# A change to a kernel

A Trainium2 kernel in raw Bass. Each change is traced through the code before it is run; then its result is given, and at the end why.

## The inputs

From the reference program:

~~~python
D_MODEL = 2048
BATCH = 1
SEQ = 256
DEPTH = 1
CTX_LEN = 256
GRID_W = 64
HEAD_DIM = 128
ATT_W = (3 * D_MODEL) // 4
N_Q_HEADS = ATT_W // HEAD_DIM
N_KV_HEADS = 4
Q_PER_KV = N_Q_HEADS // N_KV_HEADS
KV_W = N_KV_HEADS * HEAD_DIM
FNET_W = D_MODEL // 4
N_FNET_GROUPS = 4
FNET_GROUP = FNET_W // N_FNET_GROUPS
ROPE_THETA = 10000.0
ROPE_AXIS_DIM = HEAD_DIM // 2
ROPE_NFREQ = ROPE_AXIS_DIM // 2
Q_BLOCK = 128
EPS = 1e-6
OFF_Q = 0
OFF_K = OFF_Q + ATT_W
OFF_V = OFF_K + KV_W
OFF_ZA = OFF_V + KV_W
OFF_UB = OFF_ZA + ATT_W
OFF_ZB = OFF_UB + FNET_W
OFF_GA = OFF_ZB + FNET_W
OFF_GB = OFF_GA + D_MODEL
IN_W = OFF_GB + D_MODEL
R_ZA = 0
R_UB = OFF_UB - OFF_ZA
R_ZB = OFF_ZB - OFF_ZA
R_GA = OFF_GA - OFF_ZA
R_GB = OFF_GB - OFF_ZA
DEPTH_2 = 2
N_MIXERS = 2
N_SSD_LAYERS = (DEPTH_2 + 1) // 2
N_DSA_LAYERS = DEPTH_2 // 2
DN_ALPHA = (2.0 * DEPTH_2) ** 0.25
DN_BETA = (8.0 * DEPTH_2) ** -0.25
LN_EPS = 1e-5
RMS_EPS = 1e-6
SSD_EXPAND = 2
SSD_D_INNER = SSD_EXPAND * D_MODEL
def setup_inputs(seed=0):
    out = dict(first_inputs(seed))
    for name, value in second_inputs(seed + 1).items():
        if name != "x":
            out[name + "_2"] = value
    return out
def setup_inputs(seed=0):
    import zlib
    import numpy as np
    out = dict(_drawn_inputs(seed))
    spreads = {}
    factors = {'ctx': 3.193,
     'b_ada': 7.295,
     'norm_g': 8.0,
     'q_norm_g': 8.0,
     'k_norm_g': 8.0,
     'final_g': 4.876,
     'ssd_conv_b_2': 5.303,
     'ssd_d_skip_2': 25.742,
     'ssd_norm_g_2': 7.802,
     'dsa_q_norm_g_2': 8.0,
     'dsa_kv_norm_g_2': 8.0}
    for name, (base, spread) in spreads.items():
        noise = np.random.default_rng([zlib.crc32(name.encode()), seed]).standard_normal(out[name].shape)
        drawn = base * np.exp(spread * noise) if base else spread * noise
        out[name] = __import__('jax').numpy.asarray(drawn.astype(out[name].dtype))
    for name, factor in factors.items():
        out[name] = (out[name] * factor).astype(out[name].dtype)
    return out
~~~

## The kernel

This version passes the check below. Parts that the changes do not touch are left out, as marked.

~~~python
from contextlib import ExitStack
import numpy as np
import concourse.bass as bass
from concourse import mybir
F32 = mybir.dt.float32
F32R = mybir.dt.float32r
ALU = mybir.AluOpType
ACT = mybir.ActivationFunctionType
AX_X = mybir.AxisListType.X
ds = bass.ds
P = 128
L = 256
TT = L // P
D = 2048
KD = D // P
# ... lines 16 to 21 stand in the diff
COL_Q, COL_K, COL_V, COL_ZA, COL_UB, COL_ZB, COL_GA, COL_GB = 0, 1536, 2048, 2560, 4096, 4608, 5120, 7168
G, R, HD, NS = 8, 8, 64, 128
# ... lines 24 to 40 left out
T_TX = T_ROPE
# ... lines 42 to 53 left out
LO = 8192
# ... lines 55 to 115 left out
def build(nc, a, out, acs_dram):
    TILES = tile_list()
    NU = 2 * len(TILES)
    FIRST = {}
# ... lines 120 to 147 left out
    def ready(seg, b=0):
        per = 2 * (1 + max(t[2] for t in TILES if t[0] == seg))
        return 2 * FIRST[seg] + per + per * b
    with ExitStack() as ctx:
# ... lines 152 to 167 left out
        gatedf = nc.alloc_sbuf_tensor_at("gatedf", [P, 2 * 32 * L], F32, offset=at)
# ... lines 169 to 172 left out
        side = nc.alloc_sbuf_tensor_at("side", [P, 4096], F32, offset=at)
# ... lines 174 to 180 left out
        t1 = nc.alloc_sbuf_tensor_at("t1", [P, 256], F32, offset=at)
# ... lines 182 to 184 left out
        sm = nc.alloc_sbuf_tensor_at("sm", [P, 96], F32, offset=at)
# ... lines 186 to 188 left out
        tx = tables[:, T_TX:T_TX + 1792]
        ps = ctx.enter_context(nc.psum_tensor("ps", [P, 8, 512], F32))
# ... lines 191 to 193 left out
        units_used = sem("units_used")
        act_freed = sem("act_freed")
# ... lines 196 to 241 left out
        def each(engine, turns, body):
            body(0)
            if turns > 1:
                with engine.Fori(1, turns) as i:
                    body(i)
        def last_apart(engine, seg, turns, body):
            after = max(n for n, t in enumerate(TILES) if t[0] == seg) + 1
# ... lines 249 to 268 left out
        S = {n: sem(n) for n in names}
        block = ctx.enter_context(nc.Block())
        @block.sync
        def _(sp):
# ... lines 273 to 278 left out
            def segment(seg, per, nblocks):
                n0 = FIRST[seg]
                def two(i):
                    for k in range(2):
                        for j in range(per):
                            load(n0 + k * per + j, 2 * i + k, i, 2 * per)
                each(sp, nblocks // 2, two)
# ... lines 286 to 313 left out
        def _(e):
# ... lines 315 to 323 left out
            def splits(u0, n, i=0, step=0):
                for u in range(u0, u0 + n):
                    if u < NU:
                        split(u, i, step)
            def fixed():
                e.wait_ge(S["small_loaded"], 16 * 13)
            def segment(seg, per, nblocks, epilogue):
                u0 = 2 * FIRST[seg]
                def two(i):
                    for k in range(2):
                        splits(u0 + (k * per * 2) + 4, 2 * per, i, 4 * per)
                        epilogue(2 * i + k, k)
                last_apart(e, seg, nblocks // 2, two)
# ... lines 337 to 376 left out
            for n in range(4):
                splits(4 + 4 * n, 4)
                src = x[:, n, :] if n < 2 else side[:, (n - 2) * D:(n - 1) * D]
# ... lines 380 to 385 left out
            for n in range(4):
                src = x[:, n, :] if n < 2 else side[:, (n - 2) * D:(n - 1) * D]
# ... lines 388 to 397 left out
            for n in range(8):
                r, q = (gated if n % 2 else act), n // 2
                o = SPARE + (n % 2) * 1024
# ... lines 401 to 406 stand in the diff
                splits(u0 + 8 * b + 4, 8)
                e.wait_ge(units_used, ready("in", b))
                if b in (0, 2, 3, 4):
                    for tt in range(4 if b == 0 else 2):
                        bank = tt if b == 0 else (0 if b % 2 == 0 else 2) + tt
# ... lines 412 to 417 left out
                elif b == 1:
                    for tt in range(4):
                        e.activation(gatedf[:, LO2 + 2048 + tt * 512:LO2 + 2560 + tt * 512], ps[:, 4 + tt, :],
                                     ACT.Copy).then_inc(act_freed if tt == 3 else S["half_read"], 1)
                elif b == 5:
                    for tt in range(2):
                        e.activation(gatedf[:, HI2 + 3072 + tt * 512:HI2 + 3584 + tt * 512], ps[:, 2 + tt, :],
                                     ACT.Copy).then_inc(act_freed if tt == 1 else S["half_read"], 1)
                else:
                    for n in range(2):
                        bank = (0 if b % 2 == 0 else 2) + n
# ... lines 429 to 434 stand in the diff
            for g in range(4):
# ... lines 436 to 443 left out
            def kv_turn(kv):
                def exps(j):
# ... lines 446 to 450 left out
                    for tt in range(2):
                        e.activation(probs[:, tt * 512:(tt + 1) * 512], ps[:, 4 + 2 * (j % 2) + tt, :], ACT.Exp,
                                     bias=sm[:, 58 + tt:59 + tt], scale=ATT_SCALE,
# ... lines 454 to 472 left out
                high(1)
# ... lines 474 to 479 stand in the diff
                def sig(b, k, seg=seg, o=o, after=after):
                    e.wait_ge(units_used, ready(seg, b) - after)
                    for n in range(2):
                        fixed()
                        e.activation(gatedf[:, ds(o + n * 512 + 1024 * b, 512)], ps[:, 2 * k + n, :],
                                     ACT.Sigmoid).then_inc(act_freed if n == 1 else S["half_read"], 1)
# ... lines 486 to 500 left out
            for q in range(4):
                for n in range(2):
                    piece = x[:, n, q * 512:(q + 1) * 512]
                    e.activation(piece, piece, ACT.Copy, scale=sm[:, 44 + n:45 + n]).then_inc(S["scaled2"], 1)
            def high_x(turned, done):
                for q in range(4):
                    e.wait_ge(turned, q + 1)
                    b = 4 + 2 * (q % 2)
# ... lines 509 to 522 stand in the diff
                        e.wait_ge(S["conv_done"], b + nb + 1)
                    else:
                        e.wait_ge(dve_freed, freed("ssd_x") + nb + b)
                    fixed()
                    e.activation(dst[:, n * 512:(n + 1) * 512], tx[:, n * 512:(n + 1) * 512],
                                 ACT.Silu).then_inc(S["conv_silu"], 1)
# ... lines 529 to 533 left out
            def conv_x(i):
                for k in range(2):
                    b = 2 * i + k
                    ahead = 2 * FIRST["ssd_x"] + 8 * k + 4
# ... lines 538 to 543 left out
            def conv_bc(i):
                for k in range(2):
                    b = 2 * i + k
                    ahead = 2 * FIRST["ssd_bc"] + 8 * k + 4
                    splits(ahead, 4, i, 16)
                    if k == 0 and isinstance(i, int) and i == 0:
                        x_tokens(7, 1)
# ... lines 551 to 563 stand in the diff
            U0 = 2 * FIRST["ssd_out"]
            e.wait_ge(units_used, ready("ssd_z", 7))
            def scan_turn(g):
                def ahead(m):
                    if not isinstance(g, int):
                        split(U0 - 8 + m, g, 8)
                def decay(n):
# ... lines 571 to 574 left out
                    for h in range(4 * n, 4 * n + 4):
                        for tt in range(2):
                            o = h * 384 + tt * 256
                            w = 256 - tt * 128
                            ins = e.activation(ex[:, o:o + w], rb[:, h * 256 + tt * 128:h * 256 + 256], ACT.Relu,
                                               scale=-1.0, bias=sm[:, 76 + tt * 8 + h:77 + tt * 8 + h])
# ... lines 581 to 595 left out
                ahead(8)
                e.wait_ge(S["y_step"], 4 * g + 3)
                e.activation(sm[:, 40:42], sm[:, 36:38], ACT.Sqrt).then_inc(S["y_act"], 1)
                e.wait_ge(S["y_step"], 4 * g + 4)
# ... lines 600 to 613 stand in the diff
                e.wait_ge(stats, 1)
                e.activation(sm[:, 40:42], sm[:, 38:40], ACT.Sqrt).then_inc(act_sem, 1)
                e.wait_ge(rstd, 1)
                for q in range(4):
                    for n in range(2):
                        piece = x[:, n, q * 512:(q + 1) * 512]
                        e.activation(piece, piece, ACT.Identity, scale=sm[:, 44 + n:45 + n],
# ... lines 621 to 626 stand in the diff
            for n in range(2):
                e.activation(tx[:, n * 512:(n + 1) * 512], ps[:, n, :], ACT.Copy).then_inc(act_freed if n == 1 else S["half_read"], 1)
            splits(u0 + 12, 8)
            e.wait_ge(units_used, ready("lat_kv"))
            for n in range(2):
                e.activation(tx[:, 1024 + n * 336:1360 + n * 336], ps[:, 2 + n, 0:336], ACT.Copy).then_inc(act_freed if n == 1 else S["half_read"], 1)
            e.wait_ge(act_freed, freed("lat_kv"))
# ... lines 634 to 653 left out
            for h in range(16):
# ... lines 655 to 658 left out
                e.activation(gatedf[:, o:o + 384], ps[:, 4 + h % 4, 0:384], ACT.Relu, scale=1.0 / 32).then_inc(S["idx_relu"], 1)
            def gate_silu(b, k):
                e.wait_ge(units_used, ready("lat_gate", b))
                for n in range(2):
                    fixed()
# ... lines 664 to 669 stand in the diff
                        n = 4 * (t - 1) + h
# ... lines 671 to 726 left out
        def _(e):
# ... lines 728 to 733 left out
            def splits(u0, n, i=0, step=0):
                for u in range(u0, u0 + n):
                    if u < NU:
                        split(u, i, step)
            def segment(seg, per, nblocks, epilogue):
                u0 = 2 * FIRST[seg]
                def two(i):
                    for k in range(2):
                        splits(u0 + (k * per * 2) + 4, 2 * per, i, 4 * per)
                        epilogue(2 * i + k, k)
                last_apart(e, seg, nblocks // 2, two)
# ... lines 745 to 784 left out
            def affine(n):
# ... lines 786 to 788 left out
                for c in range(4):
                    o = SPARE + v * 1024 + c * 256
                    t = (HI2 if v else LO) + (4 * q + c) * 256
                    e.tensor_scalar(gatedf[:, o:o + 256], gatedf[:, t:t + 256],
                                    mod[:, 2 * v, 4 * q + c:4 * q + c + 1], mod[:, 2 * v + 1, 4 * q + c:4 * q + c + 1],
                                    ALU.mult, ALU.add).then_inc(S["h_affine"], 1)
            affine(0)
            for n in range(8):
                if n < 7:
                    affine(n + 1)
# ... lines 799 to 804 stand in the diff
                nonlocal steps
                steps += 1
                ins.then_inc(S["rope_step"], 1)
# ... lines 808 to 810 left out
            for b in range(10):
                splits(u0 + 8 * b + 4, 8)
                if b in (0, 2, 3, 4):
                    for tt in range(4 if b == 0 else 2):
                        bank = tt if b == 0 else (0 if b % 2 == 0 else 2) + tt
                        src = ps[:, bank, :].rearrange("p (h d) -> p h d", d=DH)
# ... lines 817 to 839 left out
                        if tt < 2:
# ... lines 841 to 851 left out
                            step(e.tensor_tensor(heads, heads, cc.unsqueeze(1).to_broadcast([P, 4, DH]), ALU.mult))
# ... lines 853 to 858 stand in the diff
                            gatedf[:, LO + 3072:LO + 4096].rearrange("p (b c) -> p b c", b=2),
# ... lines 860 to 863 left out
            def kv_turn(kv):
# ... lines 865 to 897 left out
                rest(1)
# ... lines 899 to 904 stand in the diff
            segment("gate_a", 4, 4, lambda b, k: None)
            def gate_rows(b, k):
                e.wait_ge(units_used, ready("gate_b", b))
                e.tensor_scalar(side[0:4, ds(D + 512 * b, 512)], ps[0:4, 4 + k, :], 1.0, None,
                                ALU.mult).then_inc(S["rows_read"], 1)
            segment("gate_b", 8, 4, gate_rows)
            def proj(b, k):
                e.wait_ge(units_used, ready("proj", b))
# ... lines 913 to 948 left out
            for q in range(4):
                for n in range(2):
                    e.wait_ge(S["scaled2"], 2 * q + n + 1)
                    v = x[:, n, q * 512:(q + 1) * 512]
                    e.tensor_tensor(v, v, side[:, D + q * 512:D + (q + 1) * 512], ALU.mult).then_inc(S["normed2"], 1)
            def low_x(hi, done):
                for q in range(4):
                    e.wait_ge(hi, q + 1)
                    b = 4 + 2 * (q % 2)
# ... lines 958 to 990 stand in the diff
                    e.wait_ge(S["conv_silu"], 2 * nb + 2 * b)
                    before = 14 * nb + 14 * b
                    for s in range(4):
                        for fc in range(4):
                            ch = 4 * b + ch0 + fc
                            o = (fc % 2) * 256
                            src = ps[:, 2 * k + fc // 2, o:o + 256]
# ... lines 998 to 1001 left out
                            else:
                                e.wait_ge(S["conv_step"], before + 4 * s - 3 + fc)
                                ins = e.scalar_tensor_tensor(out=acc[:, s:], in0=src[:, :L - s],
                                                             scalar=vec[:, ds(ch + V_CW + 48 * (3 - s), 1)],
                                                             in1=acc[:, s:], op0=ALU.mult, op1=ALU.add)
# ... lines 1007 to 1009 left out
                                ins.then_inc(S["conv_step"], 1)
# ... lines 1011 to 1017 stand in the diff
            e.wait_ge(S["x_scaled"], 1)
            ex = actf[:, 1024:4096]
            xdt = actf[:, 7168:8192]
            cbm = t0[:, 0:384]
            U0 = 2 * FIRST["ssd_out"]
            def add_out(t, g):
                n = 4 * g - 4 + t
                e.wait_ge(units_used, ready("ssd_out", n))
                e.wait_ge(dve_freed, freed("ssd_out", n - 4))
                v = x[:, :, t * 512:(t + 1) * 512]
                e.tensor_tensor(v, ps[:, 2 * (t % 2):2 * (t % 2) + 2, :], v, ALU.add).then_inc(dve_freed, 1)
            def scan_turn(g):
                def ahead(m):
                    if not isinstance(g, int):
                        split(U0 - 8 + m, g, 8)
                def add(t):
                    if not isinstance(g, int):
                        add_out(t, g)
# ... lines 1036 to 1064 left out
                e.tensor_tensor(yb.rearrange("p (b c) -> p b c", b=2), ps[:, 5:7, :], yb.rearrange("p (b c) -> p b c", b=2),
                                ALU.add).then_inc(S["y_step"], 1)
                e.wait_ge(S["y_step"], 4 * g + 1)
                e.tensor_tensor(yb, yb, gatedf[:, ds(1024 * g + LO, 1024)], ALU.mult).then_inc(S["y_step"], 1)
                ahead(8)
                e.wait_ge(S["y_act"], 3 * g + 2)
                e.tensor_scalar(sm[:, 36:38], sm[:, 32:34], 1.0 / 512, EPS, ALU.mult, ALU.add).then_inc(S["y_step"], 1)
                e.wait_ge(S["y_act"], 3 * g + 3)
                e.reciprocal(sm[:, 44:46], sm[:, 40:42]).then_inc(S["y_step"], 1)
# ... lines 1074 to 1087 stand in the diff
                add_out(t, G)
            def residual(seg, name):
                def go(b, k):
                    e.wait_ge(units_used, ready(seg, b))
                    for tt in range(2):
                        v = x[:, tt, ds(512 * b, 512)]
                        e.scalar_tensor_tensor(out=v, in0=v, scalar=ALPHA, in1=ps[:, 2 * k + tt, :], op0=ALU.mult,
                                               op1=ALU.add).then_inc(dve_freed if tt else S[name], 1)
                return go
            def layer_norm(seg, dve, stats, act_sem, rstd, rows):
# ... lines 1098 to 1112 left out
                for q in range(4):
# ... lines 1114 to 1117 left out
                    for n in range(2):
                        e.wait_ge(dve, 11 + 4 * q + n + 1)
                        v = x[:, n, q * 512:(q + 1) * 512]
# ... lines 1121 to 1126 stand in the diff
            e.tensor_scalar(sm[:, 36:38], sm[:, 32:34], 1.0 / 512, EPS, ALU.mult, ALU.add).then_inc(S["lat_mean"], 1)
            e.tensor_scalar(sm[:, 38:40], sm[:, 34:36], 1.0 / 256, EPS, ALU.mult, ALU.add).then_inc(S["lat_mean"], 1)
            e.wait_ge(S["lat_root"], 1)
            e.reciprocal(sm[:, 44:48], sm[:, 40:44]).then_inc(S["lat_rstd"], 1)
            for tt in range(2):
                o = 1024 + tt * 336 + 256
                e.tensor_copy(t1[:, tt * 128:(tt + 1) * 128].rearrange("p (r d) -> p r d", r=2),
                              tx[:, o:o + 64].unsqueeze(1).to_broadcast([P, 2, 64])).then_inc(S["lat_act"], 1)
            e.wait_ge(S["lat_turned"], 1)
            for c in range(6):
                bank, o = (4 + c // 2, (c % 2) * 256) if c < 4 else (6, (c - 4) * 256)
# ... lines 1138 to 1146 left out
            bias = side[:, 3456:3840]
# ... lines 1148 to 1173 left out
            e.tensor_scalar(bias, score, -3.2e38, NEG, ALU.is_gt, ALU.mult).then_inc(S["idx_step"], 1)
            e.wait_ge(S["idx_step"], 67)
            for lo in (0, 256):
# ... lines 1177 to 1182 stand in the diff
                    if softmax:
                        n = 4 * (t - 1) + h
# ... lines 1185 to 1252 left out
            add = residual("lat_out", "half_read")
# ... lines 1254 to 1258 left out
        def _(e):
            def fixed():
# ... lines 1261 to 1266 stand in the diff
                e.tensor_copy(side[:, 2048:2816].rearrange("p (t c) -> p t c", t=2),
                              gatedf[:, HI2:HI2 + 3072].rearrange("p (t c) -> p t c", t=2)[:, :, ds(384 * kv, 384)]
                              ).then_inc(S["q_staged"], 1)
                e.wait_ge(S["o_ready"], 3 * kv)
                fixed()
                e.tensor_copy(side[:, 2816:3328].rearrange("p (t c) -> p t c", t=4),
                              gatedf[:, LO2 + 2048:LO2 + 4096].rearrange("p (t c) -> p t c", t=4)[:, :, ds(128 * kv, 128)]
# ... lines 1274 to 1296 stand in the diff
                e.wait_ge(S["diff_ready"], 2 * g)
                e.dma_start(actf[:, 5120:7168], acs_dram[ds(8 * g, 8), :].rearrange("h l -> (h l)").partition_broadcast(P)
                            ).then_inc(S["r_loaded"], 16)
                fixed()
                e.tensor_copy(sm[:, 76:92].rearrange("p (t h) -> p t h", t=2),
                              t1[:, 0:128].rearrange("p (t h) -> p t h", t=2)[:, :, ds(8 * g, 8)]).then_inc(S["acs_staged"], 1)
                e.wait_ge(S["cb_ready"], g)
                fixed()
                e.tensor_copy(tx[:, 1024:1280], side[:, ds(256 * g, 256)]).then_inc(S["b_staged"], 1)
                e.wait_ge(S["y_lo"], 4 * g)
                fixed()
                e.tensor_copy(sm[:, 72:76], vec[:, ds(4 * g + V_SSDG, 4)]).then_inc(S["g_staged"], 1)
            each(e, G, stage_scan)
# ... lines 1310 to 1315 stand in the diff
            bc(side[:, D:2 * D], a["ln_b_2"][1, :], S["fin_rows"])
# ... lines 1317 to 1322 left out
        def _(e):
# ... lines 1324 to 1334 left out
            def features_out(bank, hi, lo, slot, c, first, last):
                for f in range(4):
# ... lines 1337 to 1339 left out
                    e.matmul(o, wh, hi, start=first and f % 2 == 0, stop=False, skip_group_check=True)
                    e.matmul(o, wh, lo, start=False, stop=False, skip_group_check=True)
                    ins = e.matmul(o, wl, hi, start=False, stop=last and f % 2 == 1, skip_group_check=True)
# ... lines 1343 to 1352 stand in the diff
                        return features_out(bank, src[:, 0, kc, :], src[:, 1, kc, :], slot, c, first, last)
                    unit(u0 + m, i, step, body)
            def pair_free(n, i=0):
                for sem_, who in ((act_freed, "act"), (dve_freed, "dve")):
                    if n >= 2 and isinstance(i, int) and freed_count(who, n + 2 * i - 2):
                        e.wait_ge(sem_, freed_count(who, n + 2 * i - 2))
            def segment(seg, per, nblocks, body):
                n0 = BI[seg]
                who = BLOCKS[n0][1]
                mine = act_freed if who == "act" else dve_freed
                other, its = (dve_freed, "dve") if who == "act" else (act_freed, "act")
                pair_free(n0)
                def two(i):
                    for k in range(2):
                        done = freed_count(who, n0 - 1) - 1 + k
                        if done >= 0:
                            e.wait_ge(mine, done + 2 * i)
                        if k == 1 and freed_count(its, n0 - 1):
                            e.wait_ge(other, freed_count(its, n0 - 1))
                        body(2 * i + k, k, i, 2 * FIRST[seg] + 2 * per * k, 4 * per)
                each(e, nblocks // 2, two)
# ... lines 1374 to 1387 left out
            def modulation(b, k, i, u0, step, cols=cols, bank=0, m0=0, n=8):
                for m in range(m0, m0 + n):
                    def body(c, slot, m=m):
                        kc = 2 * m + c
# ... lines 1392 to 1405 left out
            for b in range(4, 8):
                e.wait_ge(dve_freed, b - 1)
                for half in range(2):
                    modulation(b, b % 2, 0, 8 * b + 4 * half, 0, m0=4 * half, n=4)
                    n = 2 * (b - 4) + half
                    src = gatedf if n < 4 else side
# ... lines 1412 to 1419 left out
            for c in range(32):
# ... lines 1421 to 1426 stand in the diff
                if b < 2:
                    for m in range(8):
                        if b == 0 and m % 2 == 0:
                            e.wait_ge(S["h_lo"], m + 2)
                        def body(c, slot, m=m, b=b):
                            kc = 2 * m + c
# ... lines 1433 to 1438 left out
                    e.wait_ge(dve_freed, freed("in", 0))
# ... lines 1440 to 1445 stand in the diff
                for tt in range(4):
# ... lines 1447 to 1449 left out
            e.wait_ge(act_freed, freed("in", 5))
# ... lines 1451 to 1470 left out
            def kv_turn(kv):
# ... lines 1472 to 1507 left out
                scores(2)
# ... lines 1509 to 1514 stand in the diff
                    gemm(u0, 8, act, 2 * k, by_token, i, step)
                return go
            segment("gate_a", 4, 4, from_act(False))
# ... lines 1518 to 1540 left out
            def turn_x(norm, value, gap, low_done, done):
                for q in range(4):
                    e.wait_ge(norm, value + gap * q)
                    if q >= 2:
                        e.wait_ge(low_done, q - 1)
# ... lines 1546 to 1558 stand in the diff
                    o = (256, 384, 1536, 1664)[n]
                    ins = e.transpose(ps[:, 5, n * 64:(n + 1) * 64], tx[0:64, o:o + P], ident[0:64, 0:64])
                ins.then_inc(S["dt_turned"], 1)
            def turn_group(b, k):
                e.wait_ge(S["conv_silu"], 2 * b + 2)
                e.wait_ge(S["xt_copied"], b)
                for fc in range(4):
                    for tt in range(2):
                        o = LO + k * 1024 + fc * 256 + tt * P
# ... lines 1568 to 1581 stand in the diff
                    turn_group(7, 1)
# ... lines 1583 to 1589 stand in the diff
            U0 = 2 * FIRST["ssd_out"]
            e.wait_ge(act_freed, freed("ssd_z", 7))
            def out_tile(t, g):
                n = 4 * g - 4 + t
                e.wait_ge(dve_freed, freed("ssd_out", n - 2))
                bank = 2 * (t % 2)
                for m in range(2):
                    def body(c, slot, m=m):
                        kc = 2 * m + c
# ... lines 1599 to 1605 left out
            def scan_turn(g):
# ... lines 1607 to 1631 left out
                for c in range(4):
                    for tt in range(2):
                        o = tt * 512 + c * P
                        ins = e.transpose(ps[:, 5 + c // 2, (c % 2) * 256 + tt * P:(c % 2) * 256 + (tt + 1) * P],
                                          tx[:, o:o + P], ident)
                    if c % 2 == 1:
                        ins.then_inc(S["y_turned"], 1)
            each(e, G, scan_turn)
# ... lines 1640 to 1649 stand in the diff
            turn4(lambda c, tt: tx[:, tt * 512 + c * P:tt * 512 + (c + 1) * P], 0, 4)
# ... lines 1651 to 1664 left out
            for h in range(16):
# ... lines 1666 to 1669 left out
                bank = 4 + h % 4
                e.matmul(ps[:, bank, 0:128], qa[:, 0:P], gatedf[r, 2048:2176], start=True, stop=True)
# ... lines 1672 to 1677 stand in the diff
                w = actf[:, (1 - k) * 3072:(2 - k) * 3072]
# ... lines 1679 to 1760 left out
def kernel(**inputs):
# ... lines 1762 to 1774 left out
    acs = nc.dram_tensor("acs_dram", (64, L), F32, kind="Internal").ap()
# ... lines 1776 to 1778 left out
~~~

## The check

Each version is built for the chip and then run in the instruction-level simulator with its race detector on. The run must end, and the outputs must be finite and agree with the reference within bounds. A version can fail by a data race, a semaphore race, a deadlock, NaN or inf, wrong values, a read of memory that it has not written, or a refusal by the build. The simulator fills memory that was never written with NaN and refuses most reads of bytes that still belong to an earlier tile. The race detector takes semaphore waits and drains, with what follows from them, as order. Queue order serves between TensorE's matmuls and transposes, except in the row-tile case below; on another engine it does not order a compute instruction's write after an earlier compute instruction's read, whatever the distance. It also counts as data races, when nothing orders them, two engines on one PSUM bank and 32-partition quadrant, reads included; two matmuls from different row tiles of one tiling mode into one bank and quadrant; and two Pool instructions in which different Q7 cores both read or both write the same 16 partitions, the cores being counted from each operand's start partition. A wait on an engine's compute instruction covers its earlier compute instructions. Most reads of SBUF or PSUM bytes last written under another tensor's name are refused, padding included.

## Change 1, to the kernel above

~~~diff
--- before.py
+++ after.py
@@ -16,6 +16,7 @@
 CB = 512
 EPS = 1e-6
 LN_EPS = 1e-5
+UPTO = 99
 ROPE_STEPS = 68
 HQ, HKV, DH = 12, 4, 128
 ATT_SCALE = DH ** -0.5
@@ -401,6 +402,7 @@
                 e.wait_ge(S["h_affine"], 4 * n + 4)
                 e.activation(r[:, 0, 4 * q:4 * q + 4, :], gatedf[:, o:o + 1024].rearrange("p (c t) -> p c t", c=4),
                              ACT.Copy).then_inc(S["h_hi"], 1)
+            if UPTO < 2: return
             u0 = 2 * FIRST["in"]
             nrope = 0
             for b in range(10):
@@ -429,6 +431,7 @@
                         o = LO + (b - 6) * 1024 + n * 512
                         e.activation(gatedf[:, o:o + 512], ps[:, bank, :], ACT.Silu).then_inc(
                             act_freed if n == 1 else S["half_read"], 1)
+            if UPTO < 3: return
             for kv in range(HKV):
                 e.wait_ge(S["k_turned"], kv + 1)
                 e.activation(side[:, kv * 512:(kv + 1) * 512], ps[:, 4 + kv, :], ACT.Copy).then_inc(S["kt_ready"], 1)
@@ -474,6 +477,7 @@
                 turn(2)
                 high(2)
             each(e, HKV, kv_turn)
+            if UPTO < 4: return
             e.wait_ge(S["c_zero"], 2)
             c_columns(cols2, 2)
             for seg, o, after in (("gate_a", HI2, 0), ("gate_b", LO2, 2)):
@@ -509,14 +513,7 @@
                     e.activation(act[:, 0, 4 * q:4 * q + 4, :], ps[:, b:b + 2, :].rearrange("p b (c t) -> p (b c) t", c=2),
                                  ACT.Copy).then_inc(done, 1)
             high_x(S["x2_turned"], S["x2_hi"])
-            e.wait_ge(S["rows_loaded"], 16 * 5)
-            e.wait_ge(S["dt_mm"], 1)
-            e.activation(tx[0:64, 0:256], ps[0:64, 4, 0:256], ACT.Identity, bias=sm[0:64, 65:66]).then_inc(S["dt_act"], 1)
-            e.activation(sm[0:64, 66:67], sm[0:64, 64:65], ACT.Exp).then_inc(S["dt_act"], 1)
-            e.wait_ge(S["dt_step"], 1)
-            e.activation(tx[0:64, 512:768], tx[0:64, 256:512], ACT.Exp, scale=-1.0).then_inc(S["dt_act"], 1)
-            e.wait_ge(S["dt_step"], 2)
-            e.activation(tx[0:64, 1024:1280], tx[0:64, 768:1024], ACT.Ln).then_inc(S["dt_act"], 1)
+            if UPTO < 5: return
             def conv_silu(dst, nb, b):
                 for n in range(2):
                     if n == 0:
@@ -551,13 +548,34 @@
                     splits(ahead + 4, 4, i, 16)
                     conv_silu(side[:, ds(b * 1024, 1024)], 8, b)
             each(e, 2, conv_bc)
-            def z_silu(b, k):
-                e.wait_ge(units_used, ready("ssd_z", b))
-                for n in range(2):
-                    fixed()
-                    e.activation(gatedf[:, ds(b * 1024 + LO + n * 512, 512)], ps[:, 2 * k + n, :],
-                                 ACT.Silu).then_inc(act_freed if n == 1 else S["half_read"], 1)
-            segment("ssd_z", 4, 8, z_silu)
+            def dt_splits(u0):
+                e.wait_ge(S["rows_loaded"], 16 * 5)
+                e.wait_ge(S["conv_silu"], 24)
+                e.wait_ge(S["dt_mm"], 1)
+                e.activation(tx[0:64, 0:256], ps[0:64, 4, 0:256], ACT.Identity, bias=sm[0:64, 65:66]).then_inc(S["dt_act"], 1)
+                e.activation(sm[0:64, 66:67], sm[0:64, 64:65], ACT.Exp).then_inc(S["dt_act"], 1)
+                splits(u0, 1)
+                e.wait_ge(S["dt_step"], 1)
+                e.activation(tx[0:64, 512:768], tx[0:64, 256:512], ACT.Exp, scale=-1.0).then_inc(S["dt_act"], 1)
+                splits(u0 + 1, 1)
+                e.wait_ge(S["dt_step"], 2)
+                e.activation(tx[0:64, 1024:1280], tx[0:64, 768:1024], ACT.Ln).then_inc(S["dt_act"], 1)
+                splits(u0 + 2, 6)
+            def z_two(i):
+                for k in range(2):
+                    ahead = 2 * FIRST["ssd_z"] + 8 * k + 4
+                    if k == 0 and isinstance(i, int):
+                        dt_splits(ahead)
+                    else:
+                        splits(ahead, 8, i, 16)
+                    b = 2 * i + k
+                    e.wait_ge(units_used, ready("ssd_z", b))
+                    for n in range(2):
+                        fixed()
+                        e.activation(gatedf[:, ds(b * 1024 + LO + n * 512, 512)], ps[:, 2 * k + n, :],
+                                     ACT.Silu).then_inc(act_freed if n == 1 else S["half_read"], 1)
+            each(e, 4, z_two)
+            if UPTO < 6: return
             e.activation(x[:, :, :], x[:, :, :], ACT.Copy, scale=ALPHA).then_inc(S["x_scaled"], 1)
             ex = actf[:, 1024:4096]
             rb = actf[:, 5120:7168]
@@ -600,14 +618,15 @@
                 for n in range(2):
                     part = tx[:, n * 512:(n + 1) * 512]
                     e.activation(part, part, ACT.Copy, scale=sm[:, 44 + n:45 + n]).then_inc(S["y_ready"], 1)
-                for m in range(9, 12):
-                    ahead(m)
+                ahead(9)
+                ahead(10)
                 e.wait_ge(S["g_staged"], g + 1)
                 for c in range(4):
                     if c % 2 == 0:
                         e.wait_ge(S["y_turned"], 2 * g + 1 + c // 2)
                     e.activation(act[:, 0, c, :], ps[:, 5 + c // 2, (c % 2) * 256:(c % 2) * 256 + 256], ACT.Copy,
                                  scale=sm[:, 72 + c:73 + c]).then_inc(S["y_hi"], 1)
+                ahead(11)
             each(e, G, scan_turn)
             splits(U0 + 60, 8)
             def layer_norm(stats, act_sem, rstd):
@@ -621,6 +640,7 @@
                                      bias=sm[:, 46 + n:47 + n]).then_inc(act_sem, 1)
             layer_norm(S["ln_stats"], S["ln_act"], S["ln_rstd"])
             high_x(S["x3_turned"], S["x3_hi"])
+            if UPTO < 7: return
             u0 = 2 * FIRST["lat_q"]
             splits(u0 + 4, 8)
             e.wait_ge(units_used, ready("lat_q"))
@@ -664,6 +684,7 @@
                     e.activation(gatedf[:, ds(b * 1024 + LO + n * 512, 512)], ps[:, 2 * k + n, :],
                                  ACT.Silu).then_inc(act_freed if n == 1 else S["half_read"], 1)
             segment("lat_gate", 4, 8, gate_silu)
+            if UPTO < 8: return
             def heads_turn(t, k, ahead, i, softmax=True, project=True):
                 def soft(h):
                     if softmax:
@@ -799,6 +820,7 @@
                 e.wait_ge(S["h_hi"], n + 1)
                 o = SPARE + (n % 2) * 1024
                 low(gatedf[:, o:o + 1024], gated if n % 2 else act, 4 * (n // 2), 4).then_inc(S["h_lo"], 1)
+            if UPTO < 2: return
             u0 = 2 * FIRST["in"]
             steps = 0
             def step(ins):
@@ -853,6 +875,7 @@
                             settle()
                             step(e.tensor_tensor(dst, dst, tmp, ALU.add))
             assert steps == ROPE_STEPS, steps
+            if UPTO < 3: return
             e.wait_ge(S["dft2"], 1)
             mixed = side[:, 2048:3072]
             e.tensor_tensor(mixed.rearrange("p (b c) -> p b c", b=2), ps[:, 0:2, :],
@@ -899,6 +922,7 @@
                 gate(2)
                 rest(2)
             each(e, HKV, kv_turn)
+            if UPTO < 4: return
             e.wait_ge(S["o_ready"], 12)
             e.memset(cols2.bitcast(F32), 0.0).then_inc(S["c_zero"], 1)
             c_rest(cols2, 2)
@@ -958,33 +982,7 @@
                     e.tensor_tensor(act[:, 1, 4 * q:4 * q + 4, :], ps[:, b:b + 2, :].rearrange("p b (c t) -> p (b c) t", c=2),
                                     act[:, 0, 4 * q:4 * q + 4, :].bitcast(F32), ALU.subtract).then_inc(done, 1)
             low_x(S["x2_hi"], S["x2_lo"])
-            y, mag, ee, u, ln, dd, dt = (tx[0:64, n * 256:(n + 1) * 256] for n in range(7))
-            adt, acs, rec = u, mag, ee
-            def step(n, ins):
-                ins.then_inc(S["dt_step"], 1)
-            e.wait_ge(S["dt_act"], 1)
-            step(1, e.scalar_tensor_tensor(out=mag, in0=y, scalar=-1.0, in1=y, op0=ALU.mult, op1=ALU.max))
-            e.wait_ge(S["dt_act"], 3)
-            step(2, e.tensor_scalar(u, ee, 1.0, None, ALU.add))
-            e.wait_ge(S["dt_step"], 2)
-            step(3, e.scalar_tensor_tensor(out=dd, in0=u, scalar=-1.0, in1=ee, op0=ALU.add, op1=ALU.subtract))
-            e.wait_ge(S["dt_step"], 3)
-            step(4, e.reciprocal(rec, u))
-            e.wait_ge(S["dt_step"], 4)
-            step(5, e.tensor_tensor(dd, dd, rec, ALU.mult))
-            e.wait_ge(S["dt_act"], 4)
-            e.wait_ge(S["dt_step"], 5)
-            step(6, e.tensor_tensor(ln, ln, dd, ALU.subtract))
-            e.wait_ge(S["dt_step"], 6)
-            step(7, e.scalar_tensor_tensor(out=dt, in0=y, scalar=0.0, in1=ln, op0=ALU.max, op1=ALU.add))
-            step(8, e.memset(dd, 1.0))
-            e.wait_ge(S["dt_step"], 8)
-            step(9, e.tensor_scalar(adt, dt, sm[0:64, 66:67], -1.0, ALU.mult, ALU.mult))
-            e.wait_ge(S["dt_step"], 9)
-            step(10, e.tensor_tensor_scan(acs, dd, adt, 0.0, ALU.mult, ALU.add))
-            e.wait_ge(S["dt_turned"], 1)
-            e.tensor_copy(t1[:, :], ps[:, 5, 0:256]).then_inc(S["dt_ready"], 1)
-            e.wait_ge(S["acs_stored"], 16)
+            if UPTO < 5: return
             def conv(nb, ch0):
                 def go(b, k):
                     e.wait_ge(units_used, ready("ssd_x") + nb + b)
@@ -1011,7 +1009,47 @@
                 return go
             segment("ssd_x", 4, 8, conv(0, 0))
             segment("ssd_bc", 4, 4, conv(8, 32))
-            segment("ssd_z", 4, 8, lambda b, k: None)
+            y, mag, ee, u, ln, dd, dt = (tx[0:64, n * 256:(n + 1) * 256] for n in range(7))
+            adt, acs, rec = u, mag, ee
+            def dt_splits(u0):
+                def step(ins):
+                    ins.then_inc(S["dt_step"], 1)
+                e.wait_ge(S["dt_act"], 1)
+                step(e.scalar_tensor_tensor(out=mag, in0=y, scalar=-1.0, in1=y, op0=ALU.mult, op1=ALU.max))
+                splits(u0, 1)
+                e.wait_ge(S["dt_act"], 3)
+                step(e.tensor_scalar(u, ee, 1.0, None, ALU.add))
+                splits(u0 + 1, 1)
+                e.wait_ge(S["dt_step"], 2)
+                step(e.scalar_tensor_tensor(out=dd, in0=u, scalar=-1.0, in1=ee, op0=ALU.add, op1=ALU.subtract))
+                e.wait_ge(S["dt_step"], 3)
+                step(e.reciprocal(rec, u))
+                splits(u0 + 2, 1)
+                e.wait_ge(S["dt_step"], 4)
+                step(e.tensor_tensor(dd, dd, rec, ALU.mult))
+                e.wait_ge(S["dt_act"], 4)
+                e.wait_ge(S["dt_step"], 5)
+                step(e.tensor_tensor(ln, ln, dd, ALU.subtract))
+                e.wait_ge(S["dt_step"], 6)
+                step(e.scalar_tensor_tensor(out=dt, in0=y, scalar=0.0, in1=ln, op0=ALU.max, op1=ALU.add))
+                step(e.memset(dd, 1.0))
+                splits(u0 + 3, 1)
+                e.wait_ge(S["dt_step"], 8)
+                step(e.tensor_scalar(adt, dt, sm[0:64, 66:67], -1.0, ALU.mult, ALU.mult))
+                e.wait_ge(S["dt_step"], 9)
+                step(e.tensor_tensor_scan(acs, dd, adt, 0.0, ALU.mult, ALU.add))
+                splits(u0 + 4, 4)
+                e.wait_ge(S["dt_turned"], 1)
+                e.tensor_copy(t1[:, :], ps[:, 5, 0:256]).then_inc(S["dt_ready"], 1)
+            def z_two(i):
+                for k in range(2):
+                    ahead = 2 * FIRST["ssd_z"] + 8 * k + 4
+                    if k == 0 and isinstance(i, int):
+                        dt_splits(ahead)
+                    else:
+                        splits(ahead, 8, i, 16)
+            each(e, 4, z_two)
+            if UPTO < 6: return
             e.wait_ge(act_freed, freed("ssd_z", 7))
             e.wait_ge(units_used, ready("ssd_z", 7))
             e.wait_ge(S["xt_copied"], 8)
@@ -1074,14 +1112,14 @@
                 ahead(9)
                 add(2)
                 ahead(10)
-                ahead(11)
-                add(3)
                 for c in range(4):
                     if c % 2 == 0:
                         e.wait_ge(S["y_hi"], 4 * g + 2 + c)
                     e.scalar_tensor_tensor(out=act[:, 1, c, :], in0=ps[:, 5 + c // 2, (c % 2) * 256:(c % 2) * 256 + 256],
                                            scalar=sm[:, 72 + c:73 + c], in1=act[:, 0, c, :].bitcast(F32),
                                            op0=ALU.mult, op1=ALU.subtract).then_inc(S["y_lo"], 1)
+                ahead(11)
+                add(3)
             each(e, G, scan_turn)
             for t in range(4):
                 splits(U0 + 60 + 2 * t, 2)
@@ -1121,6 +1159,7 @@
                         e.tensor_tensor(v, v, side[:, D + q * 512:D + (q + 1) * 512], ALU.add).then_inc(dve, 1)
             layer_norm("ssd_out", S["ln_dve"], S["ln_stats"], S["ln_act"], S["ln_rstd"], S["ln_rows"])
             low_x(S["x3_hi"], S["x3_lo"])
+            if UPTO < 7: return
             u0 = 2 * FIRST["lat_q"]
             splits(u0 + 4, 16)
             e.wait_ge(S["lat_sq"], 4)
@@ -1177,6 +1216,7 @@
                 v = bias[:, lo:lo + 128]
                 e.tensor_tensor(v, v, tables[:, T_NEG:T_NEG + 128], ALU.add).then_inc(S["idx_done"], 1)
             segment("lat_gate", 4, 8, lambda b, k: None)
+            if UPTO < 8: return
             e.wait_ge(S["idx_done"], 2)
             def heads_turn(t, k, ahead, i, softmax=True):
                 def top(h):
@@ -1261,6 +1301,7 @@
                 e.wait_ge(S["small_loaded"], 16 * 13)
             def bc(dst, src, done):
                 e.dma_start(dst, src.partition_broadcast(P)).then_inc(done, 16)
+            if UPTO < 3: return
             def stage(kv):
                 e.wait_ge(S["qt_turned"], 3 * kv)
                 fixed()
@@ -1274,23 +1315,25 @@
                               ).then_inc(S["v_staged"], 1)
             e.wait_ge(S["mix_lo"], 1)
             each(e, HKV, stage)
+            if UPTO < 4: return
             e.wait_ge(S["proj_lo"], 4)
             bc(side[:, 0:D], a["b_ada"][2 * D:3 * D], S["bias_loaded"])
             e.wait_ge(S["gate_turned"], 1)
             bc(side[:, D:2 * D], a["final_g"], S["final_loaded"])
             e.wait_ge(dve_freed, freed("out", 3))
+            if UPTO < 5: return
             e.wait_ge(S["out_step"], 8)
             bc(t0[:, 384:448], a["ssd_d_skip_2"], S["rows_loaded"])
             e.dma_start(sm[0:64, 64:65], a["ssd_a_log_2"].rearrange("(h o) -> h o", o=1)).then_inc(S["rows_loaded"], 16)
             e.dma_start(sm[0:64, 65:66], a["ssd_dt_bias_2"].rearrange("(h o) -> h o", o=1)).then_inc(S["rows_loaded"], 16)
-            e.wait_ge(S["normed2"], 8)
             for n in range(2):
-                e.dma_start(side[:, n * 512:(n + 1) * 512].rearrange("p (c h) -> p c h", c=8),
+                e.dma_start(gatedf[:, LO + 4096 + n * 512:LO + 4608 + n * 512].rearrange("p (c h) -> p c h", c=8),
                             a["ssd_w_in_2"][n * 1024:(n + 1) * 1024, 10240:10304].rearrange("(c p) h -> p c h", p=P)
                             ).then_inc(S["rows_loaded"], 16)
             e.wait_ge(S["dt_step"], 10)
             e.dma_start(acs_dram, tx[0:64, 256:512]).then_inc(S["acs_stored"], 16)
             e.wait_ge(S["acs_stored"], 16)
+            if UPTO < 6: return
             e.wait_ge(units_used, ready("ssd_z", 7))
             e.wait_ge(S["conv_silu"], 24)
             def stage_scan(g):
@@ -1310,6 +1353,7 @@
             e.wait_ge(S["cb_ready"], G)
             bc(side[:, 0:D], a["ln_g_2"][0, :], S["ln_rows"])
             bc(side[:, D:2 * D], a["ln_b_2"][0, :], S["ln_rows"])
+            if UPTO < 8: return
             e.wait_ge(S["hs_masked"], 32)
             e.wait_ge(units_used, 2 * FIRST["lat_out"])
             bc(side[:, 0:D], a["ln_g_2"][1, :], S["fin_rows"])
@@ -1343,10 +1387,12 @@
                 return ins
             def tok(src, kc, tt):
                 return src[:, 0, kc, tt * P:(tt + 1) * P], src[:, 1, kc, tt * P:(tt + 1) * P]
-            def gemm(u0, n, src, bank, by_token, i=0, step=0, w=CB, kc0=0, starts=True, ends=True):
+            def gemm(u0, n, src, bank, by_token, i=0, step=0, w=CB, kc0=0, starts=True, ends=True, after=None):
                 for m in range(n):
                     def body(c, slot, m=m):
                         kc = kc0 + 2 * m + c
+                        if after is not None and kc % 4 == 0:
+                            e.wait_ge(after, kc // 4 + 1)
                         first, last = starts and m == 0 and c == 0, ends and m == n - 1 and c == 1
                         if by_token:
                             return tokens_out((bank, bank + 1), (tok(src, kc, 0), tok(src, kc, 1)), kc, slot, c, first, last, w)
@@ -1421,6 +1467,7 @@
                 ins = e.matmul(ps[:, 4, 2 * c:2 * c + 2], actf[0:4, c * P:(c + 1) * P],
                                tables[0:4, T_SEL:T_SEL + 2], start=True, stop=True)
             ins.then_inc(S["mod_turned"], 1)
+            if UPTO < 2: return
             e.wait_ge(S["mod_ready"], 2)
             for b in range(10):
                 u0 = 2 * FIRST["in"] + 8 * b
@@ -1440,6 +1487,7 @@
                 else:
                     pair_free(BI["in"] + b)
                 gemm(u0, 8, act, 2 * (b % 2), b < 6)
+            if UPTO < 3: return
             e.wait_ge(S["rope_step"], ROPE_STEPS)
             e.wait_ge(act_freed, freed("in", 1))
             for kv in range(HKV):
@@ -1509,6 +1557,7 @@
                 mix(1)
                 mix(2)
             each(e, HKV, kv_turn)
+            if UPTO < 4: return
             e.wait_ge(S["o_gated"], 12)
             def from_act(by_token):
                 def go(b, k, i, u0, step):
@@ -1546,13 +1595,14 @@
                     turn4(lambda c, tt: x[:, tt, c * P:(c + 1) * P], q, 4 + 2 * (q % 2)).then_inc(done, 1)
             e.wait_ge(S["gate_ready"], 1)
             turn_x(S["normed2"], 2, 2, S["x2_lo"], S["x2_turned"])
-            e.wait_ge(S["x2_lo"], 4)
-            e.wait_ge(S["rows_loaded"], 16 * 5)
-            for kc in range(KD):
-                for v in range(2):
-                    ins = e.matmul(ps[0:64, 4, 0:256], side[:, kc * 64:(kc + 1) * 64], act[:, v, kc, :].bitcast(F32),
-                                   start=kc == 0 and v == 0, stop=kc == KD - 1 and v == 1)
-            ins.then_inc(S["dt_mm"], 1)
+            if UPTO < 5: return
+            def dt_product():
+                w = gatedf[:, LO + 4096:LO + 5120]
+                for kc in range(KD):
+                    for v in range(2):
+                        ins = e.matmul(ps[0:64, 4, 0:256], w[:, kc * 64:(kc + 1) * 64], act[:, v, kc, :].bitcast(F32),
+                                       start=kc == 0 and v == 0, stop=kc == KD - 1 and v == 1)
+                ins.then_inc(S["dt_mm"], 1)
             def turn_dt():
                 e.wait_ge(S["dt_step"], 10)
                 for n in range(4):
@@ -1568,14 +1618,12 @@
                         ins = e.transpose(ps[:, 4 + 2 * k + tt, fc * P:(fc + 1) * P], gatedf[:, o:o + P], ident)
                 ins.then_inc(S["xt_turned"], 1)
             def x_block(b, k, i, u0, step):
-                gemm(u0, 4, act, 2 * k, False, i, step, ends=False)
-                if k == 0 and isinstance(i, int):
-                    turn_dt()
-                else:
-                    if k == 1 and isinstance(i, int):
-                        e.wait_ge(S["dt_ready"], 1)
+                first = k == 0 and isinstance(i, int)
+                after = S["x2_lo"] if first else None
+                gemm(u0, 4, act, 2 * k, False, i, step, ends=False, after=after)
+                if not first:
                     turn_group(b - 1, (k + 1) % 2)
-                gemm(u0 + 4, 4, act, 2 * k, False, i, step, kc0=8, starts=False)
+                gemm(u0 + 4, 4, act, 2 * k, False, i, step, kc0=8, starts=False, after=after)
             def bc_block(b, k, i, u0, step):
                 gemm(u0, 4, act, 2 * k, False, i, step, ends=False)
                 if k == 0 and isinstance(i, int) and i == 0:
@@ -1583,7 +1631,15 @@
                 gemm(u0 + 4, 4, act, 2 * k, False, i, step, kc0=8, starts=False)
             segment("ssd_x", 4, 8, x_block)
             segment("ssd_bc", 4, 4, bc_block)
-            segment("ssd_z", 4, 8, from_act(True))
+            e.wait_ge(S["rows_loaded"], 16 * 5)
+            e.wait_ge(S["xt_copied"], 8)
+            dt_product()
+            def z_block(b, k, i, u0, step):
+                gemm(u0, 8, act, 2 * k, True, i, step)
+                if k == 0 and isinstance(i, int):
+                    turn_dt()
+            segment("ssd_z", 4, 8, z_block)
+            if UPTO < 6: return
             ex = actf[:, 1024:4096]
             bst = tx[:, 1024:1280]
             xdt = actf[:, 7168:8192]
@@ -1640,10 +1696,10 @@
             for t in range(4):
                 out_tile(t, G)
             turn_x(S["ln_dve"], 15, 4, S["x3_lo"], S["x3_turned"])
-            e.wait_ge(S["x3_lo"], 4)
+            if UPTO < 7: return
             u0 = 2 * FIRST["lat_q"]
             pair_free(BI["lat_q"])
-            gemm(u0, 8, act, 0, True)
+            gemm(u0, 8, act, 0, True, after=S["x3_lo"])
             pair_free(BI["lat_kv"])
             gemm(u0 + 8, 8, act, 2, True, w=336)
             e.wait_ge(S["lat_normed"], 4)
@@ -1672,6 +1728,7 @@
                 e.matmul(ps[:, bank, 128:384], qa[:, P:2 * P], gatedf[r, 2048:2304],
                          start=True, stop=True).then_inc(S["idx_scores"], 1)
             segment("lat_gate", 4, 8, from_act(False))
+            if UPTO < 8: return
             e.wait_ge(act_freed, freed("lat_gate", 7))
             e.wait_ge(S["idx_relu"], 16)
             def heads_turn(t, k, u0, i, attend=True, project=True):
~~~

### Trace

1. Hunks in the diff's order.
   - `UPTO = 99` and `if UPTO < n: return` in the ACT, DVE, Pool and PE bodies.
   - ACT: the dt block leaves its place after `high_x` and goes into `dt_splits`, called in the first `ssd_z` turn; `z_two` replaces `segment("ssd_z", ...)`.
   - ACT scan: `ahead(11)` moves behind the `y_hi` copies.
   - DVE: the dt chain moves likewise, and the `acs_stored` wait goes. `ahead(11)` and `add(3)` move behind `y_lo`.
   - Pool: the dt weights go to `gatedf[LO+4096:LO+5120]` instead of `side[0:1024]`; the `normed2` wait goes.
   - PE: `gemm(after=)`; `dt_product` (bank 4) runs after `ssd_bc`; `turn_dt` (bank 5) runs after z block 0; the `dt_ready` wait goes; the `x2_lo` and `x3_lo` waits become per-quarter waits.

2. `UPTO` is 99, so no return is taken and the full program is built.

3. `after`: does PE read `act` before its quarter is written? At kc = 0, 4, 8, 12 it waits for 1, 2, 3, 4, and `low_x` increments once per four chunks. A low write waits for its `hi`, so both halves are covered. For `ssd_x` the halves use kc0 = 0 and 8, giving waits 1, 2 then 3, 4. `turn_group(0, 0)` at k=1 writes banks 4 and 5 only after the `x2_lo` 4 wait, so the turned x there has been read. For `lat_q`, eight units cover kc 0..15, and `lat_kv` follows the wait for 4. Closed.

4. Weights in `gatedf`: LO = 8192, so columns 12288..13311 of 16384. They are written by DMA under the name `gatedf` and read by PE under that name after `rows_loaded` 80, which is all five DMAs. Could something overwrite them first? `turn_group` reads LO + k*1024 + fc*256 + tt*128, below LO+2048. B and C go to `side`, which explains the move. z block 4 writes LO+4096..LO+5119, but ACT has waited for `dt_mm` 1 in its first z turn. Before the DMA, Pool waits for `dve_freed` of ("out", 3) and `out_step` 8, so the out products have read their operands. Whether the norm's scratch lies in this range is in left-out lines; nothing printed puts it there.

5. Bank 4 and `tx`. The earlier writers of banks 4 and 5 are the group turns, and PE waits for `xt_copied` 8 before `dt_product`; the product therefore meets no reader. `tx[:, 0:1024]` is the conv accumulator and Silu source. ACT waits for `conv_silu` 24 = 2*(8+4) before writing `tx[0:64, 0:256]`, and DVE's first dt write waits for `dt_act` 1, which follows. z products use banks 0 to 3 only, so no PE access meets the ACT read of bank 4 or the DVE read of bank 5.

6. dt counts. ACT makes dt_act 1 and 2, then waits for dt_step 1, makes 3, waits for 2, makes 4. DVE makes step 1 after dt_act 1, step 2 after 3, steps 3 to 5, waits for dt_act 4, then 6 to 10. Every read of a DVE result on DVE has its `dt_step` wait (2, 3, 4, 5, 6, 8, 9), and each engine's pair of waits is acyclic.

7. Do the interleaved splits deadlock? Units 0..3 of z are split ahead. PE block 0 needs 0..7. ACT splits 4 before dt_step 1, 5 before dt_step 2, 6..11 after Ln. DVE splits 4, 5, 6, then 7 after step 8, and 8..11 after step 10. PE uses 0..7 and only then waits for dt_step 10, which needs no unit above 7. DVE waits for `dt_turned` after splitting 8..11, whose places come from units 4..7 if four are held; PE has used these before `turn_dt`. No cycle appears.

8. Later z turns. `splits(ahead, 8, i, 16)` at k=1, i=3 covers offsets 60..67, so 64..67 are the first four `ssd_out` units. `last_apart` formerly handled this turn, and its body is left out. The printed use of `ssd_out` is two K chunks of 512 columns per unit, like z, so the crossing shows no different shape. In the scan g=1 begins with U0+m, matching the four units already split.

9. Removed orders. `t1` is copied by DVE after `dt_turned`, and Pool reads it in `stage_scan`. `conv_silu` 24 no longer covers that. Does another wait? Pool also waits for `units_used` of z block 7; the later z units need DVE splits that stand after the `t1` copy in DVE's program, and a wait on an engine's compute instruction covers its earlier compute instructions. The chain closes it. For PE's next write of bank 5 in the scan, the last z units carry the same DVE order.

10. The `acs_stored` wait on DVE kept `tx[0:64, 256:512]` whole while the DMA read it. The next writer is `yb` in the scan. Pool waits for `acs_stored` 16 before `r_loaded`, `acs_staged` and `b_staged`; scan work depending on those is ordered. The first `yb` write is in left-out lines, so this stays a residual risk rather than a finding. Pool's own `tx[:, 1024:1280]` write follows `dt_step` 10 and, by step 9's chain, the turns.

11. Scan tail: `y_lo` now overwrites `act[:, 1, ...]` before `add(3)`, whose wait on `ssd_out` used to show that PE had read the old y. Is there a WAR race? PE's turn ends with the transposes that raise `y_turned`; that turn's `out_tile` calls come before them in its program. The PSUM page of the Trainium skill says matmuls start and complete in program order. ACT waits for `y_turned` before `y_hi`, and DVE waits for `y_hi`, so the old read is over. `ahead(11)` is U0+8(g-1)+11, needed only next turn; its place frees with unit 7, used by `out_tile(3)`. `add(3)` is awaited only from the next turn on. No cycle.

12. Operands: `dt_product` is F32 by F32 into 64 partitions by 256 columns of one bank, starting the bank's group once; this is the old product with another SBUF source. Legal.

13. No fault follows from the printed lines. The riskiest new access is `y_lo` ahead of `add(3)`, closed by `y_turned` through `y_hi`. The `acs` DMA against the first `yb` write and the unseen `last_apart` remain as doubt. The forecast is a pass.

Verdict before the run: it passes the check (chance of passing: 77 in 100).

### Result

The version failed with a data race.

~~~text
RaceCondition: Single-core race (core 0)
WRITE(tables_59) without proper synchronization with prior op READ(tables_59) that updates acs_stored to 16, but this WRITE only waited on acs_stored >= 0. The prior op is SDMA packets on SWDGE queue 0 (qPoolDynamic) engines 0,1,2,3,4,5,6,7,8,9,10,11,12,13,14,15 (#7 on engine 0).
Prior Instruction I-7238 :  PL DMACopy wait:S[dt_step]>=10 out=[dt.float32@acs_dram_set:[[256, 64], [1, 256]]] in=[dt.float32@tables_59_set+1154:[[2690, 64], [1, 256]]] queue=qPoolDynamic mode=Copy oob_is_err=True cce_op=AluOpType.bypass single_packet=False ant_dge_precooked=False  update:S[acs_stored]+=16
Current Instruction I-5730 : DVE TensorTensor wait:S[y_turned]>=0 out=[dt.float32@tables_59_set+898:[[2690, 128], [1, 1024]]] in=[dt.float32@gatedf_55_set:[[16384, 128], [1, 1024]], dt.float32@t0_61_set+384:[[512, 128], [0, 2], [1, 8], [0, 64]]] op=AluOpType.mult  update:S[xdt_step]++1
~~~

## Trying a fix

Step 10 names it: I-7238 reads tx[0:64, 256:512] (tables_59+1154), and DVE I-5730, the 1024-wide multiply at +898, overwrites it, having waited only for acs_stored >= 0. The change removed DVE's wait for 16. Restoring it before the scan orders the write and keeps DVE's z splits free of the wait.

~~~diff
--- before.py
+++ after.py
@@ -1054,4 +1054,5 @@
             e.wait_ge(units_used, ready("ssd_z", 7))
             e.wait_ge(S["xt_copied"], 8)
+            e.wait_ge(S["acs_stored"], 16)
             e.wait_ge(S["x_scaled"], 1)
             ex = actf[:, 1024:4096]
~~~

The full count 16 shows that the store has read its source before DVE enters the scan. Pool issues the store after dt_step 10, which DVE raised in the first z turn, and Pool needs nothing later from DVE first, so no cycle arises. The count stays one increment of 16. What remains is a hidden fault in the reordered scan tail or in left-out lines; y_turned through y_hi seems to cover the former, so a pass is likely. Chance of passing: 86 in 100.

The patched version passed the check.

The run confirms that the wait for 16 closes the race and that no second fault was behind it; the patched version was not run on a chip. The patch cures the fault and keeps the moved dt work. It gives up only the overlap of the `acs_dram` store with DVE's work from the `x_scaled` wait up to that write. The moved scan tail passed with the rest, but no run tested it alone.

## Why change 1 failed

The rule comes from the message: a compute write over the source of another engine's DMA needs a wait that follows from the DMA's end, and `dt_step` 10 only starts this one. The DMA page of the Trainium skill agrees that the full semaphore count is the ordering an author has. Before the change, DVE's wait behind the copy into `t1` protected these lines.

A chip has no other order here. z blocks 1 to 7 lie between, so the DMA would likely be done, but a late one would store wrong `acs` values (not run).

The trace in hindsight. Step 10 went wrong in its weighing. It named the right pair, then said "scan work depending on those is ordered" and left the first write as "a residual risk". Pool's wait orders, on the other engines, only what depends on Pool's later increments (such as `r_loaded`, `acs_staged`, `b_staged`). A DVE write to `tx` whose operands are `gatedf` and `t0` needs none of them. After the scan that raises `dt_step` to 10, DVE's printed waits before `scan_turn` are on `dt_turned`, `act_freed`, `units_used`, `xt_copied` and `x_scaled`, and none comes from `acs_stored`; the waits inside `split` are in left-out lines. That the scan rewrites `tx[:, 0:1024]` shows in the printed Copy on `part = tx[:, n * 512:(n + 1) * 512]`. The patched version supplies the missing wait.

The writer in the message fits the first `yb` write that step 10 meant; the definition of `yb` is not printed.

Step 5 said "z products use banks 0 to 3 only, so no PE access meets the ACT read of bank 4 or the DVE read of bank 5", but `turn_dt` writes bank 5 in that stretch. What closes it is DVE's wait on `dt_turned`.

To carry over. When a wait on a DMA that reads a buffer is removed, list the later compute writes to that buffer, on that engine and on any engine that was ordered through it, and find, for each, an order that follows from the DMA's completion; on the other engines, a wait on another queue orders only work that depends on that queue's later increments.
